# A change to a kernel

A Trainium2 kernel in Tile for eight cores. Each change is traced through the code before it is run; then its result is given, and at the end why.

## The inputs

From the reference program:

~~~python
D_MODEL = 2048
BATCH = 1
SEQ = 256
DEPTH = 2
CHUNK = 64
N_MIXERS = 2
POOL_WINDOWS = (2, 4, 8, 16)
N_POOL_GROUPS = len(POOL_WINDOWS)
POOL_GROUP_DIM = D_MODEL // N_POOL_GROUPS
HGRN_EXPAND = 128
HGRN_HEADS = D_MODEL // HGRN_EXPAND
HGRN_DK = HGRN_EXPAND
HGRN_DV = D_MODEL // HGRN_HEADS
D_FF = -(-8 * D_MODEL // (3 * 256)) * 256
N_MOD = 6
EPS = 1e-6
kernel_name = 'hybrid_pool_hgrn2_adaln_trunk'
_drawn_inputs = setup_float32
def setup_float32(seed: int = 0) -> dict:
    key = jax.random.key(0)
    ks = jax.random.split(key, 16)
    n_pool = (DEPTH + 1) // 2
    n_hgrn = DEPTH // 2
    D, G = D_MODEL, POOL_GROUP_DIM
    nrm = jax.random.normal
    f32 = jnp.float32
    return {
        'x': nrm(ks[0], (BATCH, SEQ, D), f32),
        'c': nrm(ks[1], (BATCH, D), f32),
        'norm_mix_gain': 1.0 + 0.02 * nrm(ks[2], (DEPTH, D), f32),
        'norm_ffn_gain': 1.0 + 0.02 * nrm(ks[3], (DEPTH, D), f32),
        'w_ada': 0.5 * D ** -0.5 * nrm(ks[4], (DEPTH, D, N_MOD * D), f32),
        'b_ada': 0.02 * nrm(ks[5], (DEPTH, N_MOD * D), f32),
        'pool_w': G ** -0.5 * nrm(ks[6], (n_pool, N_POOL_GROUPS, G, G), f32),
        'pool_scale': 1.0 + 0.02 * nrm(ks[7], (n_pool, D), f32),
        'hgrn_w_in': D ** -0.5 * nrm(ks[8], (n_hgrn, D, 4 * D), f32),
        'hgrn_w_out': D ** -0.5 * nrm(ks[9], (n_hgrn, D, D), f32),
        'hgrn_norm_gain': 1.0 + 0.02 * nrm(ks[10], (n_hgrn, D), f32),
        'hgrn_lb': 1.0 + 0.1 * nrm(ks[11], (DEPTH, D), f32),
        'w_ffn_in': D ** -0.5 * nrm(ks[12], (DEPTH, D, 2 * D_FF), f32),
        'w_ffn_out': D_FF ** -0.5 * nrm(ks[13], (DEPTH, D_FF, D), f32),
        'final_gain': 1.0 + 0.02 * nrm(ks[14], (D,), f32),
    }
def setup_float32(seed=0):
    import zlib
    import numpy as np
    out = dict(_drawn_inputs(seed))
    spreads = {}
    factors = {'norm_mix_gain': 5.737,
     'norm_ffn_gain': 6.68,
     'pool_scale': 8.0,
     'hgrn_norm_gain': 8.0,
     'hgrn_lb': 3.54,
     'final_gain': 2.781}
    for name, (base, spread) in spreads.items():
        noise = np.random.default_rng([zlib.crc32(name.encode()), seed]).standard_normal(out[name].shape)
        drawn = base * np.exp(spread * noise) if base else spread * noise
        out[name] = __import__('jax').numpy.asarray(drawn.astype(out[name].dtype))
    for name, factor in factors.items():
        out[name] = (out[name] * factor).astype(out[name].dtype)
    return out
def setup_inputs():
    return {k: jnp.asarray(v).astype(jnp.bfloat16) for k, v in setup_float32(0).items()}
~~~

## The kernel

This version passes the check below.

~~~python
import numpy as np
import ml_dtypes
from concourse import mybir, bass
F32 = mybir.dt.float32
BF = mybir.dt.bfloat16
ALU = mybir.AluOpType
ACT = mybir.ActivationFunctionType
AX = mybir.AxisListType
EPS = 1e-6
NL = 8
LEVELS = (64, 32, 16, 8, 4, 2, 1)
def input_shard_spec():
    return {"w_ffn_out": (None, ("core_a", "core_b", "hbm"), None)}
def _bf(a):
    return np.ascontiguousarray(a).astype(ml_dtypes.bfloat16)
def _pool_table():
    pm = np.zeros((4, 256, 256), np.float32)
    for g, w in enumerate((2, 4, 8, 16)):
        for t in range(256):
            n = min(t + 1, w)
            pm[g, t - n + 1 : t + 1, t] = 1.0 / n
            pm[g, t, t] -= 1.0
    return pm.reshape(4, 2, 128, 256).transpose(0, 2, 1, 3)
def _decay_tables():
    m = np.zeros((128, 9, 128), np.float32)
    mask = np.zeros((128, 9, 128), np.float32)
    for l, h in enumerate(LEVELS):
        for t in range(128):
            b0 = (t // (2 * h)) * 2 * h
            mid = b0 + h
            if t >= mid:
                m[mid : t + 1, 1 + l, t] = 1.0
                mask[b0:mid, 1 + l, t] = 1.0
            else:
                m[t + 1 : mid, 1 + l, t] = 1.0
    for t in range(128):
        m[t + 1 :, 0, t] = 1.0
        m[: t + 1, 8, t] = 1.0
        mask[t, 0, t] = mask[t, 8, t] = 1.0
    return m.reshape(128, 9 * 128), mask.reshape(128, 9 * 128)
def kernel(tc, ins, outs):
    import contextlib
    with contextlib.ExitStack() as ctx:
        _kernel(tc, ins, outs, ctx)
def _kernel(tc, ins, outs, ctx):
    nc = tc.nc
    V, S, T = nc.vector, nc.scalar, nc.tensor
    out = outs[0]
    ET = mybir.EngineType
    def bc(ap, n):
        return ap.unsqueeze(1).to_broadcast([ap.shape[0], n, ap.shape[1]])
    m_np, mask_np = _decay_tables()
    c_id = nc.inline_tensor(_bf(np.eye(128)), name="c_id")
    c_idf = nc.inline_tensor(np.eye(128, dtype=np.float32), name="c_idf")
    c_m = nc.inline_tensor(_bf(m_np), name="c_m")
    c_mask = nc.inline_tensor(_bf(mask_np), name="c_mask")
    c_pool = nc.inline_tensor(_bf(_pool_table()), name="c_pool")
    p_s = nc.sync.partition_id()
    p_a = nc.scalar.partition_id()
    grp_s, grp_a = p_s // 2, p_a // 2
    P = ctx.enter_context(tc.sbuf_pool(name="P", bufs=1))
    W = ctx.enter_context(tc.sbuf_pool(name="W", bufs=1))
    AD = ctx.enter_context(tc.sbuf_pool(name="AD", bufs=6))
    T2 = ctx.enter_context(tc.sbuf_pool(name="T2", bufs=2))
    T1 = ctx.enter_context(tc.sbuf_pool(name="T1", bufs=1))
    PS = ctx.enter_context(tc.psum_pool(name="PS", bufs=6))
    PX = ctx.enter_context(tc.psum_pool(name="PX", bufs=2))
    def pt(shape, dt, name):
        return P.tile(shape, dt, name=name)
    def acc(shape, name):
        return PS.tile(shape, F32, name=name, tag="acc")
    def aux(shape, name):
        return PX.tile(shape, F32, name=name, tag="aux")
    rst0 = pt([128, 8, 2], F32, "rst0")
    rsc = pt([128, 8, 2], F32, "rsc")
    rx = [[pt([128, 8, 2, 129 - h], BF, f"rx{e}{h}") for h in range(2)] for e in range(2)]
    rx.append(rx[0])
    rs = [[pt([128, 8, 1], F32, f"rs{e}{h}") for h in range(2)] for e in range(3)]
    ra = [[pt([128, 8, 2, 128], BF, f"ra{h}") for h in range(2)]] * 2
    rf = [pt([128, 8, 258], BF, f"rf{h}") for h in range(2)]
    rab = [ra[1][1][:].rearrange("p r a f -> p (r a f)")[:, 1024 * i : 1024 * i + 1024].rearrange("p (r a f) -> p r a f", r=8, a=1) for i in range(2)]
    flat = [rst0, rsc] + rx[0] + rx[1] + [t for e in rs for t in e] + ra[0] + rf
    cc = ctx.enter_context(tc.collective(replica_groups=[list(range(8))], shared_outs=[t[:] for t in flat], sems=23))
    next_sem = iter(cc.sems)
    ctx.enter_context(tc.manual_schedule(engines={ET.PE, ET.SP, ET.Activation, ET.DVE, ET.Pool}))
    def gather(dst, src):
        pat = "R p f -> S p R f" if len(dst.shape) == 3 else "R p a f -> S p R a f"
        sem = next(next_sem)
        inc = cc.remote_dma_broadcast_einops(dst[:], src[:], remote_sem=sem, repeat=pat)
        cc.wait_inc(sem, inc, acquire=[dst[:]])
    def alltoall(dst, src):
        sem = next(next_sem)
        inc = cc.remote_dma_broadcast_einops(dst[:], src[:], remote_sem=sem, rearrange="R p S a f -> S p R a f")
        cc.wait_inc(sem, inc, acquire=[dst[:]])
    idb = pt([128, 128], BF, "idb")
    idf = pt([128, 128], F32, "idf")
    onesb = pt([128, 128], BF, "onesb")
    onesf = pt([128, 128], F32, "onesf")
    mm = pt([128, 9 * 128], BF, "mm")
    mask = pt([128, 9, 128], BF, "mask")
    pm = pt([128, 2, 256], BF, "pm")
    rows_c = pt([16, 128], BF, "rows_c")
    rows_p = pt([14, 256], BF, "rows_p")
    rows_q = pt([6, 256], BF, "rows_q")
    xo = pt([128, 2, 256], BF, "xo")
    fgr = pt([128, 256], BF, "fgr")
    scr = AD.tile([128, 16, 256], BF, name="scr", tag="ada")
    xg = scr[:, 0:4, :].rearrange("p a f -> p (a f)").rearrange("p (t f) -> p t f", t=2)
    xn = scr[:, 4:8, :].rearrange("p a f -> p (a f)").rearrange("p (t f) -> p t f", t=2)
    wpool = scr[:, 8:12, :]
    dT = scr[:, 12:16, :]
    V.memset(onesb[:], 1.0)
    V.memset(onesf[:], 1.0)
    x = ins["x"]
    SL = S.dma_start
    own_a = bass.ds(p_a * 256, 256)
    SL(out=rows_c[:], in_=ins["c"][0, :].rearrange("(r f) -> r f", f=128))
    SL(out=idb[:], in_=c_id[:, :])
    SL(out=xo[:], in_=x[0, :, own_a].rearrange("(t p) f -> p t f", p=128))
    warmt = pt([128, 1], F32, "warmt")
    S.activation(warmt[:], onesf[:, 0:1], ACT.Silu)
    SL(out=rows_p[0:12, :], in_=ins["b_ada"][:, :].flatten().rearrange("(m f) -> m f", f=2048)[:, own_a])
    SL(out=rows_p[12:14, :], in_=ins["norm_mix_gain"][:, own_a])
    SL(out=pm[:], in_=c_pool[bass.ds(grp_a, 1), :, :, :].rearrange("o p t f -> p (o t) f"))
    ps = aux([128, 16], "psc")
    T.matmul(ps[:], lhsT=rows_c[:], rhs=idb[0:16, 0:16], start=True, stop=True)
    cond = pt([128, 16], BF, "cond")
    S.activation(cond[:], ps[:], ACT.Silu)
    st0 = pt([128, 2], F32, "st0")
    for t in range(2):
        junk = T1.tile([128, 256], BF, name="junk0", tag="junk0")
        S.activation(junk[:], xo[:, t, :], ACT.Square, accum_out=st0[:, t : t + 1])
    gather(rst0, st0)
    SL(out=rows_q[0:1, :], in_=ins["pool_scale"][:, own_a])
    SL(out=rows_q[1:2, :], in_=ins["hgrn_norm_gain"][:, own_a])
    SL(out=rows_q[2:4, :], in_=ins["norm_ffn_gain"][:, own_a])
    SL(out=rows_q[4:6, :], in_=ins["hgrn_lb"][:, own_a])
    SL(out=idf[:], in_=c_idf[:, :])
    DEPTH = 3
    loads = []
    def L(out, in_):
        i = nc.sync.dma_start(out=out, in_=in_)
        i = getattr(i, "ins", i)
        if len(loads) >= DEPTH:
            tc.add_manual_dep(i, loads[-DEPTH].name,
                              mybir.DependencyInfo(mybir.DependencyClass.Sync, mybir.DependencyReason.DATA), reason="bound the queue")
        loads.append(i)
    def load_sq(src, name):
        t = AD.tile([128, 16, 256], BF, name=name, tag="ada")
        for a, b in ((0, 5), (5, 10), (10, 16)):
            L(t[:, a:b, :], src[128 * a : 128 * b].rearrange("(k p) f -> p k f", p=128))
        return t
    def load_ada(l, n):
        return load_sq(ins["w_ada"][l, :, bass.ds(p_s * 256 + n * 2048, 256)], f"ada{l}{n}")
    def load_wi(l, q):
        t = W.tile([128, 2, 1408], BF, name=f"wi{l}_{q}", tag=f"wi{q}")
        src = ins["w_ffn_in"][l, q * 256 : (q + 1) * 256, :]
        def cols(c0, n):
            return src[:, bass.ds(p_s * 704 + c0, n)].rearrange("(k p) f -> p k f", p=128)
        L(t[:, :, 0:704], cols(0, 704))
        nc.sync.dma_start(out=t[:, :, 704:768], in_=cols(5632 + 640, 64))
        L(t[:, :, 768:1408], cols(5632, 640))
        return t
    wot = []
    def load_wo(l):
        wot.append(W.tile([128, 2048], BF, name=f"wot{l}", tag="wot"))
        wo = []
        for q in range(4):
            t = W.tile([128, 5, 512], BF, name=f"wo{l}_{q}", tag=f"wo{q}")
            src = ins["w_ffn_out"][l, :, q * 512 : (q + 1) * 512]
            L(t[:, 0:3, :], src[0:384, :].rearrange("(k p) f -> p k f", p=128))
            L(t[:, 3:5, :], src[384:640, :].rearrange("(k p) f -> p k f", p=128))
            if q == 0:
                L(wot[l][0:64, :], ins["w_ffn_out"][l, 640:704, :])
            wo.append(t)
        return wo
    def load_h(j):
        return load_sq(ins["hgrn_w_in"][0, :, bass.ds(p_s * 256 + 2048 * j, 256)], f"whin{j}")
    ada = {}
    L(xg, x[0, :, bass.ds(grp_s * 512, 512)].rearrange("(t p) f -> p t f", p=128))
    ada[1] = load_ada(0, 1)
    ada[2] = load_ada(0, 2)
    L(wpool, ins["pool_w"][0, bass.ds(grp_s, 1), :, bass.ds((p_s % 2) * 256, 256)].rearrange("o (k p) f -> p (o k) f", p=128))
    ada[4] = load_ada(0, 4)
    ada[3] = load_ada(0, 3)
    wi0 = [load_wi(0, q) for q in range(8)]
    wo0 = load_wo(0)
    ada[5] = load_ada(0, 5)
    ada[7] = load_ada(1, 1)
    ada[6] = load_ada(1, 0)
    whin = {1: load_h(1), 0: load_h(0)}
    L(mm[:], c_m[:, :])
    whin[2] = load_h(2)
    L(mask[:], c_mask[:, :].rearrange("p (l f) -> p l f", l=9))
    whin[3] = load_h(3)
    ada[8] = load_ada(1, 2)
    ada[10] = load_ada(1, 4)
    whout = load_sq(ins["hgrn_w_out"][0, :, bass.ds(p_s * 256, 256)], "whout")
    ada[9] = load_ada(1, 3)
    wi1 = [load_wi(1, q) for q in range(8)]
    wo1 = load_wo(1)
    ada[11] = load_ada(1, 5)
    L(fgr[:], ins["final_gain"][bass.ds(p_s * 256, 256)].partition_broadcast(128))
    modt = pt([128, 12, 2], F32, "modt")
    par = pt([128, 20, 2], F32, "par")
    def matvec(n):
        ps = aux([128, 2], f"mv{n}")
        for j in range(2):
            for k in range(16):
                T.matmul(ps[:, j : j + 1], lhsT=ada[n][:, k, j * 128 : (j + 1) * 128], rhs=cond[:, k : k + 1],
                         start=(k == 0), stop=(k == 15))
        V.tensor_add(modt[:, n, :], ps[:], par[:, n, :])
    I32 = mybir.dt.int32
    def rstd(o, i, n, w=1, E=V):
        hf = T2.tile([128, 2], F32, name="nh", tag="nh")
        a = T2.tile([128, 2], F32, name="na", tag="na")
        hf, a = hf[:, 0:w], a[:, 0:w]
        E.tensor_scalar(hf, i, 0.5 / n, 0.5 * EPS, op0=ALU.mult, op1=ALU.add)
        E.tensor_scalar(o.bitcast(I32), hf.bitcast(I32), -0.5, 0x5F3759DF - (1 << 22), op0=ALU.mult, op1=ALU.add)
        if E is V:
            for _ in range(2):
                for i in range(w):
                    c = slice(i, i + 1)
                    E.scalar_tensor_tensor(a[:, c], o[:, c], hf[:, c], o[:, c], op0=ALU.mult, op1=ALU.mult)
                for i in range(w):
                    c = slice(i, i + 1)
                    E.scalar_tensor_tensor(o[:, c], a[:, c], 1.5, o[:, c], op0=ALU.subtract, op1=ALU.mult)
            return
        for _ in range(2):
            E.tensor_tensor(a, o, o, op=ALU.mult)
            E.tensor_tensor(a, a, hf, op=ALU.mult)
            E.tensor_scalar(a, a, 1.5, None, op0=ALU.subtract)
            E.tensor_tensor(o, a, o, op=ALU.mult)
    def warm(n):
        ps = aux([128, 128], "warm")
        for i in range(n):
            T.matmul(ps[:], lhsT=onesb[:], rhs=onesb[:], start=True, stop=True)
    ps = aux([128, 2, 14], "psp")
    for s_ in range(2):
        T.matmul(ps[:, s_, :], lhsT=rows_p[:, s_ * 128 : (s_ + 1) * 128], rhs=idb[0:14, 0:14], start=True, stop=True)
    V.tensor_copy(par[:, 0:14, :].rearrange("p r s -> p s r"), ps[:])
    xT = [pt([128, 2, 256], F32, f"xT{i}") for i in range(2)] * 2
    for ct in range(2):
        ps = acc([128, 256], "psxo")
        for t in range(2):
            T.matmul(ps[:, t * 128 : (t + 1) * 128], lhsT=xo[:, t, ct * 128 : (ct + 1) * 128], rhs=idb[:], start=True, stop=True)
        V.tensor_copy(xT[0][:, ct, :], ps[:])
    matvec(1)
    s0o = pt([128, 2], F32, "s0o")
    V.scalar_tensor_tensor(s0o[:], modt[:, 1, :], 1.0, par[:, 12, :], op0=ALU.add, op1=ALU.mult)
    gather(rsc, s0o)
    ss0 = pt([128, 2], F32, "ss0")
    r0 = pt([128, 2], F32, "r0")
    V.tensor_reduce(ss0[:], rst0[:].rearrange("p r t -> p t r"), axis=AX.X, op=ALU.add)
    rstd(r0[:], ss0[:], 2048.0, 2)
    for t in range(2):
        V.tensor_scalar(xn[:, t, :], xg[:, t, :], r0[:, t : t + 1], None, op0=ALU.mult)
    warm(20)
    psd = []
    for ct in range(4):
        ps = acc([128, 256], "psd")
        for t in range(2):
            T.matmul(ps[:], lhsT=xn[:, t, ct * 128 : (ct + 1) * 128], rhs=pm[:, t, :], start=(t == 0), stop=(t == 1))
        psd.append(ps)
    s0 = pt([128, 2, 2], F32, "s0")
    S.copy(s0[:], rsc[:, bass.ds(grp_a * 2, 2), :])
    for ct in range(4):
        V.tensor_scalar(dT[:, ct, :], psd[ct][:], s0[:, ct // 2, ct % 2 : ct % 2 + 1], None, op0=ALU.mult)
    ps = aux([128, 2, 6], "psq")
    for s_ in range(2):
        T.matmul(ps[:, s_, :], lhsT=rows_q[:, s_ * 128 : (s_ + 1) * 128], rhs=idb[0:6, 0:6], start=True, stop=True)
    V.tensor_copy(par[:, 14:20, :].rearrange("p r s -> p s r"), ps[:])
    matvec(2)
    g0 = pt([128, 2], F32, "g0")
    V.tensor_mul(g0[:], modt[:, 2, :], par[:, 14, :])
    for ot in range(2):
        ps = acc([128, 256], "psy")
        for ct in range(4):
            T.matmul(ps[:], lhsT=wpool[:, ct, ot * 128 : (ot + 1) * 128], rhs=dT[:, ct, :], start=(ct == 0), stop=(ct == 3))
        V.scalar_tensor_tensor(xT[1][:, ot, :], ps[:], g0[:, ot : ot + 1], xT[0][:, ot, :], op0=ALU.mult, op1=ALU.add)
    def scale_of(n, gain):
        s_ = pt([128, 2], F32, f"scale{n}")
        V.scalar_tensor_tensor(s_[:], modt[:, n, :], 1.0, par[:, gain, :], op0=ALU.add, op1=ALU.mult)
        return s_
    def send_x(e, xt, s_, shn, h):
        sl = slice(h * 128, h * 128 + 128)
        pay = T1.tile([128, 2, 129 - h], BF, name=f"pay{e}{h}", tag=f"pay{h}")
        for ct in range(2):
            V.tensor_scalar(pay[:, ct, 0:128], xt[:, ct, sl], s_[:, ct : ct + 1], None, op0=ALU.mult)
        if h == 0:
            V.tensor_copy(pay[:, :, 128], modt[:, shn, :])
        gather(rx[e][h], pay)
        sq = T1.tile([128, 2, 128], BF, name="sq", tag=f"sq{h}")
        S.activation(sq[:], xt[:, :, sl], ACT.Square)
        def stats():
            ps = aux([128, 1], "psst")
            for ct in range(2):
                T.matmul(ps[:], lhsT=sq[:, ct, :], rhs=onesb[:, 0:1], start=(ct == 0), stop=(ct == 1))
            stt = T1.tile([128, 1], F32, name=f"stt{e}{h}", tag=f"stt{h}")
            V.tensor_copy(stt[:], ps[:])
            gather(rs[e][h], stt)
        return stats
    def rstat(e, h):
        r = pt([128, 1], F32, f"r{e}{h}")
        sr = pt([128, 1], F32, f"sr{e}{h}")
        E = V if (e, h) in ((0, 0), (0, 1), (1, 0), (2, 1)) else nc.gpsimd
        rv = rs[e][h][:].rearrange("p r o -> p (r o)")
        if E is V:
            V.tensor_reduce(sr[:], rv, axis=AX.X, op=ALU.add)
        else:
            t4 = T2.tile([128, 4], F32, name="t4", tag="t4")
            E.tensor_tensor(t4[:], rv[:, 0:4], rv[:, 4:8], op=ALU.add)
            E.tensor_tensor(t4[:, 0:2], t4[:, 0:2], t4[:, 2:4], op=ALU.add)
            E.tensor_tensor(sr[:], t4[:, 0:1], t4[:, 1:2], op=ALU.add)
        rstd(r[:], sr[:], 2048.0, 1, E)
        dg = T1.tile([128, 128], F32, name="dg", tag=f"dg{h}")
        E.tensor_scalar(dg[:], idf[:], r[:], None, op0=ALU.mult)
        return dg
    def rbcast(dg, h):
        ps = aux([128, 128], "psR")
        T.matmul(ps[:], lhsT=onesf[:], rhs=dg[:], start=True, stop=True)
        R = T1.tile([128, 128], F32, name=f"R{h}", tag=f"R{h}")
        S.copy(R[:], ps[:])
        return R
    class Ffn:
        def __init__(self, l, e, wi, wo):
            self.l, self.e, self.wi, self.wo = l, e, wi, wo
            self.bias = pt([128, 6, 2], F32, f"bias{l}")
            self.u, self.R, self.ps, self.snd = {}, {}, {}, {}
            self.late = None
        def start(self, h):
            if h == 0:
                nc.gpsimd.memset(wot[self.l][64:128, :].bitcast(F32), 0.0)
            self.u[h] = T2.tile([128, 6, 128], BF, name=f"u{self.l}{h}", tag="et")
            V.memset(self.u[h][64:128, 5, :], 0.0)
        def bank(self, h, j):
            n = 129 - h
            self.ps[h, j] = acc([128, 2, n] if j < 5 else [128, n], f"psf{h}")
        def mms(self, h, j, k0, k1, first=True):
            ps = self.ps[h, j]
            for k in range(k0, k1):
                rhs = rx[self.e][h][:, k // 2, k % 2, :]
                w = self.wi[k // 2][:, k % 2, :]
                if j < 5:
                    for ab in range(2):
                        T.matmul(ps[:, ab, :], lhsT=w[:, ab * 768 + j * 128 : ab * 768 + j * 128 + 128], rhs=rhs, start=(k == 0 and ab == 0 and first), stop=(k == 15 and ab == 1), skip_group_check=True)
                else:
                    T.matmul(ps[:], lhsT=w[:, 640:768], rhs=rhs, start=(k == 0 and first), stop=(k == 15), skip_group_check=True)
        def evac(self, h, j):
            ps, R, bias, u = self.ps[h, j], self.R[h], self.bias, self.u[h]
            m = 128 if j < 5 else 64
            t = T2.tile([128, 2, 128], F32, name="tf", tag="tf")
            if j < 5:
                if h == 0:
                    V.tensor_copy(bias[:, j, :], ps[:, :, 128])
                V.tensor_tensor(t[:], ps[:, :, 0:128], bc(R[:], 2), op=ALU.mult)
            else:
                for ab in range(2):
                    lo = 64 * ab
                    if h == 0:
                        V.tensor_copy(bias[0:64, 5, ab : ab + 1], ps[lo : lo + 64, 128:129])
                    V.tensor_tensor(t[0:64, ab, :], ps[lo : lo + 64, 0:128], R[lo : lo + 64, :], op=ALU.mult)
            sg = T2.tile([128, 128], F32, name="sg", tag="sg")
            S.activation(sg[0:m], t[0:m, 0, :], ACT.Silu, bias=bias[0:m, j, 0:1])
            self.flush()
            self.late = lambda: V.scalar_tensor_tensor(u[0:m, j, :], t[0:m, 1, :], bias[0:m, j, 1:2], sg[0:m], op0=ALU.add, op1=ALU.mult)
        def flush(self):
            if self.late:
                self.late()
                self.late = None
        def tile(self, h, j):
            self.bank(h, j)
            self.mms(h, j, 0, 16)
        def out(self, h, q, mid=None, act=None):
            self.flush()
            if q == 0:
                self.snd[h] = T1.tile([128, 8, 2, 128], BF, name=f"snd{self.l}{h}", tag="snd")
            ps = acc([128, 4, 128], f"pso{h}")
            u = self.u[h]
            for o in range(4):
                for k in range(4):
                    T.matmul(ps[:, o, :], lhsT=self.wo[q][:, k, o * 128 : (o + 1) * 128], rhs=u[:, k, :], start=(k == 0 and o == 0), stop=False, skip_group_check=True)
            if mid:
                mid()
            for o in range(4):
                c0 = q * 512 + o * 128
                T.matmul(ps[:, o, :], lhsT=self.wo[q][:, 4, o * 128 : (o + 1) * 128], rhs=u[:, 4, :], start=False, stop=False, skip_group_check=True)
                T.matmul(ps[:, o, :], lhsT=wot[self.l][:, c0 : c0 + 128], rhs=u[:, 5, :], start=False, stop=True, skip_group_check=True)
            dst = self.snd[h][:, 2 * q : 2 * q + 2, :, :].rearrange("p a b f -> p (a b) f")
            if act is None:
                act = q % 2 == 1
            if act:
                S.copy(dst, ps[:])
            else:
                V.tensor_copy(dst, ps[:])
            if q == 3:
                alltoall(ra[self.l][h], self.snd[h])
        def out_ct(self, h, ct, r0, r1, act):
            self.flush()
            if ct == 0 and r0 == 0:
                self.snd[h] = T1.tile([128, 2, 8, 1, 128], BF, name=f"snd{self.l}{h}", tag="snd")
            ps = acc([128, r1 - r0, 128], f"pso{h}")
            u = self.u[h]
            for r in range(r0, r1):
                c0 = (2 * r + ct) * 128
                for k in range(5):
                    T.matmul(ps[:, r - r0, :], lhsT=self.wo[c0 // 512][:, k, c0 % 512 : c0 % 512 + 128], rhs=u[:, k, :], start=(k == 0), stop=False)
                T.matmul(ps[:, r - r0, :], lhsT=wot[self.l][:, c0 : c0 + 128], rhs=u[:, 5, :], start=False, stop=True)
            dst = self.snd[h][:, ct, r0:r1, 0, :]
            if act:
                S.copy(dst, ps[:])
            else:
                V.tensor_copy(dst, ps[:])
            if r1 == 8:
                alltoall(rab[ct], self.snd[h][:, ct])
    def ffn_red(h, xi, xo_, g_):
        ps = aux([128, 2, 128], f"psr{h}")
        for s_ in range(8):
            T.matmul(ps[:], lhsT=idb[:], rhs=ra[0][h][:, s_, :, :], start=(s_ == 0), stop=(s_ == 7))
        sl = slice(h * 128, h * 128 + 128)
        for ct in range(2):
            V.scalar_tensor_tensor(xo_[:, ct, sl], ps[:, ct, :], g_[:, ct : ct + 1], xi[:, ct, sl], op0=ALU.mult, op1=ALU.add)
    matvec(4)
    sf0 = scale_of(4, 16)
    matvec(3)
    stats = [send_x(0, xT[1], sf0, 3, h) for h in range(2)]
    for s_ in stats:
        s_()
    warm(20)
    f0 = Ffn(0, 0, wi0, wo0)
    dgs = [rstat(0, h) for h in range(2)]
    f0.start(0)
    f0.start(1)
    b0 = acc([128, 3, 129], "psf0")
    f0.ps[0, 0], f0.ps[0, 5] = b0[:, 0:2], b0[:, 2]
    for j in range(1, 5):
        f0.bank(0, j)
    pair = [aux([128, 2, 2, 128], "pair"), acc([128, 2, 2, 128], "pair1")]
    for j in range(4):
        f0.ps[1, j] = pair[j // 2][:, j % 2]
    for q in range(8):
        for j in (0, 5, 1, 2, 3, 4):
            f0.mms(0, j, 2 * q, 2 * q + 2, first=(j != 5))
            if q == 7 and j:
                if j == 5:
                    f0.evac(0, 0)
                f0.evac(0, j)
        if q >= 1:
            for j in range(4):
                f0.mms(1, j, 0 if q == 1 else 2 * q, 2 * q + 2, first=(j % 2 == 0))
        if q == 2:
            f0.R = {h: rbcast(dgs[h], h) for h in range(2)}
    for j in range(4):
        f0.evac(1, j)
    f0.tile(1, 4)
    f0.evac(1, 4)
    for q in range(4):
        f0.out(0, q)
    f0.tile(1, 5)
    f0.evac(1, 5)
    matvec(5)
    matvec(7)
    sm1 = scale_of(7, 13)
    f0.out(1, 0)
    ffn_red(0, xT[1], xT[2], modt[:, 5, :])
    matvec(6)
    stats = send_x(1, xT[2], sm1, 6, 0)
    f0.out(1, 1, stats)
    dg = rstat(1, 0)
    hb = pt([128, 4, 2], F32, "hb")
    hbh = pt([128, 4, 2], F32, "hbh")
    hbn = pt([128, 2], F32, "hbn")
    omh = pt([128, 2], F32, "omh")
    lbh = pt([128, 2], F32, "lbh")
    hng = pt([128, 2], F32, "hng")
    tiny = pt([128, 1], F32, "tiny")
    V.memset(tiny[:], 1e-30)
    dlb = pt([128, 2], F32, "dlb")
    V.tensor_sub(dlb[:], par[:, 19, :], par[:, 18, :])
    S.activation(dlb[:], dlb[:], ACT.Tanh, scale=0.5)
    V.tensor_scalar(omh[:], dlb[:], -0.25, 0.25, op0=ALU.mult, op1=ALU.add)
    V.tensor_scalar(lbh[:], dlb[:], 0.25, 0.75, op0=ALU.mult, op1=ALU.add)
    V.tensor_scalar(hng[:], par[:, 15, :], 0.5, None, op0=ALU.mult)
    kc = pt([128, 2, 128], BF, "kc")
    vts = [pt([128, 2, 128], BF, f"vt{h}") for h in range(2)]
    class Mix:
        def __init__(self, h):
            self.h, self.ps, self.z = h, {}, {}
            self.cross = 7 * h
        def proj(self, j, mid=None):
            ps = self.ps[j] = acc([128, 2, 129 - self.h], f"psh{self.h}")
            for hd in range(2):
                if mid and hd == 1:
                    mid()
                for k in range(16):
                    T.matmul(ps[:, hd, :], lhsT=whin[j][:, k, hd * 128 : (hd + 1) * 128], rhs=rx[1][self.h][:, k // 2, k % 2, :],
                             start=(k == 0), stop=(k == 15))
        def hbias(self, j):
            if self.h == 0:
                V.tensor_copy(hb[:, j, :], self.ps[j][:, :, 128])
                if j in (1, 3):
                    V.tensor_scalar(hbh[:, j, :], hb[:, j, :], 0.5, None, op0=ALU.mult)
                if j == 3:
                    V.tensor_mul(hbn[:], hb[:, 3, :], hng[:])
        def zed(self, j):
            if j != 1:
                self.hbias(j)
            z = self.z[j] = T1.tile([128, 2, 128], F32, name=f"z{j}", tag=f"z{j}")
            V.tensor_tensor(z[:], self.ps[j][:, :, 0:128], bc(self.R[:], 2), op=ALU.mult)
        def tanh(self, o, j):
            for hd in range(2):
                S.activation(o[:, hd, :], self.z[j][:, hd, :], ACT.Tanh, scale=0.5, bias=hbh[:, j, hd : hd + 1])
        def gate(self):
            self.zed(1)
            ef = T1.tile([128, 2, 128], F32, name="ef", tag="ef")
            self.tanh(ef, 1)
            for hd in range(2):
                V.tensor_scalar(ef[:, hd, :], ef[:, hd, :], omh[:, hd : hd + 1], lbh[:, hd : hd + 1], op0=ALU.mult, op1=ALU.add)
            self.lf = self.z[1]
            S.activation(self.lf[:], ef[:], ACT.Ln, bias=tiny[:])
            S.activation(warmt[:], onesf[:, 0:1], ACT.Exp)
            self.kb = T2.tile([128, 2, 128], BF, name="kb", tag="kb")
            V.tensor_scalar(self.kb[:], ef[:], -1.0, 1.0, op0=ALU.mult, op1=ALU.add)
        def qin(self):
            self.zed(0)
            self.qb = T2.tile([128, 2, 128], BF, name="qb", tag="qb")
            for hd in range(2):
                S.activation(self.qb[:, hd, :], self.z[0][:, hd, :], ACT.Identity, bias=hb[:, 0, hd : hd + 1])
        def vin(self):
            self.zed(2)
            self.vtb = T2.tile([128, 2, 128], BF, name="vtb", tag="vtb")
            for hd in range(2):
                S.activation(self.vtb[:, hd, :], self.z[2][:, hd, :], ACT.Identity, bias=hb[:, 2, hd : hd + 1])
        def vtrans(self):
            pv = aux([128, 2, 128], "pv")
            for hd in range(2):
                T.matmul(pv[:, hd, :], lhsT=self.vtb[:, hd, :], rhs=idb[:], start=True, stop=True)
            V.tensor_copy(vts[self.h][:], pv[:])
        def decay(self):
            hi = T1.tile([128, 2, 128], BF, name="hi", tag="hi")
            lo = T1.tile([128, 2, 128], BF, name="lo", tag="lo")
            ps2 = aux([128, 2, 128], "psl")
            for hd in range(2):
                T.transpose(ps2[:, hd, :], self.lf[:, hd, :], idf[:])
            V.tensor_copy(hi[:], ps2[:])
            V.tensor_sub(lo[:], ps2[:], hi[:])
            self.hl = (hi, lo)
        def decay2(self):
            self.et = []
            for hd in range(2):
                et = T2.tile([128, NL, 128], BF, name="et", tag="et")
                for b in range(2):
                    pe = acc([128, 512], "pe")
                    for i, w_ in enumerate(self.hl):
                        T.matmul(pe[:], lhsT=w_[:, hd, :], rhs=mm[:, 128 * self.h + 512 * b : 128 * self.h + 512 * b + 512], start=(i == 0), stop=(i == 1))
                    S.activation(et[:, 4 * b : 4 * b + 4, :].rearrange("p a f -> p (a f)"), pe[:], ACT.Exp)
                self.et.append(et)
        def outgate(self):
            self.zed(3)
            self.eg = T1.tile([128, 2, 128], F32, name="eg", tag="eg")
            self.tanh(self.eg, 3)
        def outgate2(self):
            self.gz, self.sg = self.z[3], self.eg
            for hd in range(2):
                S.activation(self.gz[:, hd, :], self.z[3][:, hd, :], ACT.Identity, scale=hng[:, hd : hd + 1], bias=hbn[:, hd : hd + 1])
        def outgate3(self):
            V.scalar_tensor_tensor(self.sg[:], self.eg[:], 1.0, self.gz[:], op0=ALU.add, op1=ALU.mult)
        def keys(self, hd):
            et = self.et[hd]
            if hd == 0:
                self.sm, self.sab, self.ke, self.qe, self.pss = [], [], [], [], {}
            ke = T2.tile([128, NL, 128], BF, name="ke", tag="ke")
            V.tensor_tensor(ke[:], et[:], bc(self.kb[:, hd, :], NL), op=ALU.mult)
            qe = T2.tile([128, NL, 128], BF, name="qe", tag="qe")
            V.tensor_tensor(qe[:], et[:], bc(self.qb[:, hd, :], NL), op=ALU.mult)
            self.ke.append(ke)
            self.qe.append(qe)
            if self.h == 0:
                V.tensor_copy(kc[:, hd, :], ke[:, self.cross, :])
        def scores(self, hd):
            ke, qe = self.ke[hd], self.qe[hd]
            self.pss[hd] = [acc([128, 4, 128], "pss") for b in range(2)]
            for l in range(8):
                pe = self.pss[hd][l // 4]
                if l != self.cross:
                    T.matmul(pe[:, l % 4, :], lhsT=ke[:, l, :], rhs=qe[:, l, :], start=True, stop=True)
                else:
                    T.matmul(pe[:, l % 4, :], lhsT=self.kb[:, hd, :], rhs=self.qb[:, hd, :], start=True, stop=True)
            if self.h == 1:
                pab = aux([128, 128], "pab")
                T.matmul(pab[:], lhsT=kc[:, hd, :], rhs=qe[:, 7, :], start=True, stop=True)
                sab = T2.tile([128, 128], BF, name="sab", tag="sab")
                S.copy(sab[:], pab[:])
                self.sab.append(sab)
        def masks(self, hd):
            sm = T2.tile([128, NL, 128], BF, name="sm", tag="sm")
            for b in range(2):
                V.tensor_tensor(sm[:, 4 * b : 4 * b + 4, :], self.pss[hd][b][:], mask[:, self.h + 4 * b : self.h + 4 * b + 4, :], op=ALU.mult)
            self.sm.append(sm)
        def mix(self):
            po = self.po = acc([128, 2, 128], f"po{self.h}")
            for hd in range(2):
                for l in range(8):
                    T.matmul(po[:, hd, :], lhsT=self.sm[hd][:, l, :], rhs=vts[self.h][:, hd, :], start=(l == 0), stop=(l == 7 and self.h == 0))
                if self.h == 1:
                    T.matmul(po[:, hd, :], lhsT=self.sab[hd][:], rhs=vts[0][:, hd, :], start=False, stop=True)
            ssn = self.ssn = T2.tile([128, 2], F32, name="ssn", tag="ssn")
            for hd in range(2):
                so = T1.tile([128, 128], F32, name="so", tag="so")
                S.activation(so[:], po[:, hd, :], ACT.Square, accum_out=ssn[:, hd : hd + 1])
        def norm(self):
            rn = T2.tile([128, 2], F32, name="rn", tag="rn")
            rstd(rn[:], self.ssn[:], 128.0, 2)
            self.on = T1.tile([128, 2, 128], BF, name="on", tag="on")
            for hd in range(2):
                S.activation(self.on[:, hd, :], self.po[:, hd, :], ACT.Copy, scale=rn[:, hd : hd + 1])
        def send(self):
            pn = aux([128, 2, 128], "pn")
            for hd in range(2):
                T.matmul(pn[:, hd, :], lhsT=self.on[:, hd, :], rhs=idb[:], start=True, stop=True)
            og8 = T1.tile([128, 258], BF, name=f"og{self.h}", tag=f"og{self.h}")
            V.memset(og8[:, 256:258], 0.0)
            V.tensor_tensor(og8[:, 0:256].rearrange("p (a f) -> p a f", a=2), pn[:], self.sg[:], op=ALU.mult)
            gather(rf[self.h], og8)
    def w_out(h):
        sl = slice(h * 128, h * 128 + 128)
        ps = aux([128, 2, 128], "pw")
        for ct in range(2):
            for k in range(16):
                T.matmul(ps[:, ct, :], lhsT=whout[:, k, ct * 128 : (ct + 1) * 128], rhs=rf[h][:, k // 2, (k % 2) * 128 : (k % 2) * 128 + 128], start=(k == 0), stop=(k == 15))
        for ct in range(2):
            V.scalar_tensor_tensor(xT[3][:, ct, sl], ps[:, ct, :], modt[:, 8, ct : ct + 1], xT[2][:, ct, sl], op0=ALU.mult, op1=ALU.add)
    A, B = Mix(0), Mix(1)
    f0.out(1, 2, act=False)
    f0.out(1, 3, act=False)
    A.proj(1)
    A.hbias(1)
    A.R = rbcast(dg, 0)
    A.gate()
    A.proj(0, A.decay)
    A.qin()
    A.decay2()
    A.keys(0)
    A.proj(2, lambda: ffn_red(1, xT[1], xT[2], modt[:, 5, :]))
    A.scores(0)
    stats = send_x(1, xT[2], sm1, 6, 1)
    A.keys(1)
    A.masks(0)
    matvec(8)
    A.scores(1)
    stats()
    dg = rstat(1, 1)
    A.vin()
    A.masks(1)
    A.proj(3, A.vtrans)
    A.outgate()
    A.mix()
    matvec(10)
    sf1 = scale_of(10, 17)
    A.outgate2()
    A.norm()
    A.outgate3()
    B.proj(1)
    B.R = rbcast(dg, 1)
    A.send()
    B.gate()
    B.proj(0)
    B.qin()
    B.proj(2, B.decay)
    B.vin()
    matvec(9)
    B.decay2()
    B.keys(0)
    w_out(0)
    stats = send_x(2, xT[3], sf1, 9, 0)
    B.keys(1)
    B.vtrans()
    B.scores(0)
    B.masks(0)
    B.scores(1)
    stats()
    B.masks(1)
    B.proj(3)
    B.outgate()
    B.mix()
    dgf = pt([128, 2, 128], BF, "dgf")
    f1 = Ffn(1, 2, wi1, wo1)
    ssf = pt([128, 2, 2], F32, "ssf")
    def final_sum(h, ct):
        sl = slice(h * 128, h * 128 + 128)
        ps = aux([128, 128], "psfin")
        T.matmul(ps[:], lhsT=xT[3][:, ct, sl], rhs=idf[:], start=True, stop=False)
        for s_ in range(8):
            T.matmul(ps[:], lhsT=rab[ct][:, s_, 0, :] if h else ra[1][h][:, s_, ct, :], rhs=dgf[:, ct, :], start=False, stop=(s_ == 7))
        if ct == 0:
            payf[h] = T1.tile([128, 258], BF, name=f"payf{h}", tag=f"og{h}")
        junk = T1.tile([128, 128], BF, name="junkf", tag="junk0")
        S.activation(junk[:], ps[:], ACT.Square, accum_out=ssf[:, h, ct : ct + 1])
        V.tensor_mul(payf[h][:, 128 * ct : 128 * ct + 128], ps[:], fgr[:, 128 * ct : 128 * ct + 128])
    payf = {}
    def final_send(h):
        pay = payf[h]
        V.tensor_add(pay[:, 256:257], ssf[:, h, 0:1], ssf[:, h, 1:2])
        V.scalar_tensor_tensor(pay[:, 257:258], ssf[:, h, 0:1], ssf[:, h, 1:2], pay[:, 256:257], op0=ALU.add, op1=ALU.subtract)
        gather(rf[h], pay)
    epst = pt([128, 1], F32, "epst")
    V.memset(epst[:], EPS)
    def finish(h):
        rr = pt([128, 1], F32, f"rr{h}")
        ss = pt([128, 1], F32, f"ss{h}")
        V.tensor_reduce(ss[:], rf[h][:, :, 256:258], axis=AX.XY, op=ALU.add)
        S.activation(ss[:], ss[:], ACT.Sqrt, bias=epst[:], scale=1.0 / 2048.0)
        V.reciprocal(rr[:], ss[:])
        of = AD.tile([128, 16, 256], BF, name=f"of{h}", tag="ada")
        for i, q in enumerate((nc.sync, nc.scalar)):
            V.tensor_scalar(of[:, 4 * i : 4 * i + 4, :], rf[h][:, 4 * i : 4 * i + 4, 0:256], rr[:], None, op0=ALU.mult)
            q.dma_start(out=out[0, h * 128 : (h + 1) * 128, 1024 * i : 1024 * i + 1024], in_=of[:, 4 * i : 4 * i + 4, :].rearrange("p r f -> p (r f)"))
    f1.start(0)
    for j in range(5):
        f1.bank(0, j)
    def part(q0, q1):
        for q in range(q0, q1):
            for j in range(5):
                f1.mms(0, j, 2 * q, 2 * q + 2)
    part(0, 1)
    B.outgate2()
    B.norm()
    S.activation(warmt[:], onesf[:, 0:1], ACT.Silu)
    B.outgate3()
    part(1, 2)
    B.send()
    dg = rstat(2, 0)
    part(2, 6)
    w_out(1)
    stats = send_x(2, xT[3], sf1, 9, 1)
    f1.R[0] = rbcast(dg, 0)
    part(6, 7)
    stats()
    for j in range(5):
        f1.mms(0, j, 14, 16)
        f1.evac(0, j)
    f1.tile(0, 5)
    f1.evac(0, 5)
    f1.flush()
    dg = rstat(2, 1)
    f1.start(1)
    f1.tile(1, 0)
    f1.tile(1, 1)
    f1.out(0, 0)
    f1.R[1] = rbcast(dg, 1)
    f1.evac(1, 0)
    f1.evac(1, 1)
    for q in range(1, 4):
        f1.out(0, q)
    for j in range(2, 6):
        f1.tile(1, j)
        f1.evac(1, j)
    matvec(11)
    f1.flush()
    S.activation(warmt[:], onesf[:, 0:1], ACT.Sqrt)
    for ct in range(2):
        V.tensor_scalar(dgf[:, ct, :], idf[:], modt[:, 11, ct : ct + 1], None, op0=ALU.mult)
    f1.out_ct(1, 0, 0, 4, True)
    f1.out_ct(1, 0, 4, 8, False)
    final_sum(0, 0)
    final_sum(0, 1)
    final_send(0)
    f1.out_ct(1, 1, 0, 4, True)
    f1.out_ct(1, 1, 4, 6, True)
    f1.out_ct(1, 1, 6, 8, False)
    finish(0)
    final_sum(1, 0)
    warm(20)
    final_sum(1, 1)
    final_send(1)
    finish(1)
~~~

## The check

Each version is built for the chip and then run in the instruction-level simulator with its race detector on. The run must end, and the outputs must be finite and agree with the reference within bounds. A version can fail by a data race, a semaphore race, a deadlock, NaN or inf, wrong values, a read of memory that it has not written, or a refusal by the build. The simulator fills memory that was never written with NaN and refuses most reads of bytes that still belong to an earlier tile. Tile gives a tile its slot at its first write; tiles of one tag take their slots in the order in which the code first writes them, while other ready work may be reordered; a deadlock over slots is found when the kernel is built. The race detector takes semaphore waits and drains, with what follows from them, as order. Queue order serves between TensorE's matmuls and transposes, except in the row-tile case below; on another engine it does not order a compute instruction's write after an earlier compute instruction's read, whatever the distance. It also counts as data races, when nothing orders them, two engines on one PSUM bank and 32-partition quadrant, reads included; two matmuls from different row tiles of one tiling mode into one bank and quadrant; and two Pool instructions in which different Q7 cores both read or both write the same 16 partitions, the cores being counted from each operand's start partition. A wait on an engine's compute instruction covers its earlier compute instructions. Most reads of SBUF or PSUM bytes last written under another tensor's name are refused, padding included.

## Change 1, to the kernel above

~~~diff
--- before.py
+++ after.py
@@ -116,7 +116,6 @@
     own_a = bass.ds(p_a * 256, 256)
     SL(out=rows_c[:], in_=ins["c"][0, :].rearrange("(r f) -> r f", f=128))
     SL(out=idb[:], in_=c_id[:, :])
-    SL(out=xo[:], in_=x[0, :, own_a].rearrange("(t p) f -> p t f", p=128))
     warmt = pt([128, 1], F32, "warmt")
     S.activation(warmt[:], onesf[:, 0:1], ACT.Silu)
     SL(out=rows_p[0:12, :], in_=ins["b_ada"][:, :].flatten().rearrange("(m f) -> m f", f=2048)[:, own_a])
@@ -127,6 +126,7 @@
     cond = pt([128, 16], BF, "cond")
     S.activation(cond[:], ps[:], ACT.Silu)
     st0 = pt([128, 2], F32, "st0")
+    S.copy(xo[:], xg[:, :, bass.ds((p_a % 2) * 256, 256)])
     for t in range(2):
         junk = T1.tile([128, 256], BF, name="junk0", tag="junk0")
         S.activation(junk[:], xo[:, t, :], ACT.Square, accum_out=st0[:, t : t + 1])
@@ -135,7 +135,6 @@
     SL(out=rows_q[1:2, :], in_=ins["hgrn_norm_gain"][:, own_a])
     SL(out=rows_q[2:4, :], in_=ins["norm_ffn_gain"][:, own_a])
     SL(out=rows_q[4:6, :], in_=ins["hgrn_lb"][:, own_a])
-    SL(out=idf[:], in_=c_idf[:, :])
     DEPTH = 3
     loads = []
     def L(out, in_):
@@ -189,6 +188,7 @@
     ada[7] = load_ada(1, 1)
     ada[6] = load_ada(1, 0)
     whin = {1: load_h(1), 0: load_h(0)}
+    L(idf[:], c_idf[:, :])
     L(mm[:], c_m[:, :])
     whin[2] = load_h(2)
     L(mask[:], c_mask[:, :].rearrange("p (l f) -> p l f", l=9))
@@ -231,7 +231,7 @@
             E.tensor_tensor(a, a, hf, op=ALU.mult)
             E.tensor_scalar(a, a, 1.5, None, op0=ALU.subtract)
             E.tensor_tensor(o, a, o, op=ALU.mult)
-    def warm(n):
+    def warm(n, aux=aux):
         ps = aux([128, 128], "warm")
         for i in range(n):
             T.matmul(ps[:], lhsT=onesb[:], rhs=onesb[:], start=True, stop=True)
@@ -448,7 +448,7 @@
         if q >= 1:
             for j in range(4):
                 f0.mms(1, j, 0 if q == 1 else 2 * q, 2 * q + 2, first=(j % 2 == 0))
-        if q == 2:
+        if q == 4:
             f0.R = {h: rbcast(dgs[h], h) for h in range(2)}
     for j in range(4):
         f0.evac(1, j)
@@ -632,12 +632,13 @@
             V.scalar_tensor_tensor(xT[3][:, ct, sl], ps[:, ct, :], modt[:, 8, ct : ct + 1], xT[2][:, ct, sl], op0=ALU.mult, op1=ALU.add)
     A, B = Mix(0), Mix(1)
     f0.out(1, 2, act=False)
-    f0.out(1, 3, act=False)
     A.proj(1)
     A.hbias(1)
     A.R = rbcast(dg, 0)
     A.gate()
-    A.proj(0, A.decay)
+    A.proj(0)
+    f0.out(1, 3, act=False)
+    A.decay()
     A.qin()
     A.decay2()
     A.keys(0)
@@ -645,15 +646,17 @@
     A.scores(0)
     stats = send_x(1, xT[2], sm1, 6, 1)
     A.keys(1)
-    A.masks(0)
-    matvec(8)
-    A.scores(1)
-    stats()
+    def mid_a():
+        stats()
+        A.scores(1)
+    A.proj(3, mid_a)
     dg = rstat(1, 1)
     A.vin()
+    A.masks(0)
+    A.vtrans()
     A.masks(1)
-    A.proj(3, A.vtrans)
     A.outgate()
+    matvec(8)
     A.mix()
     matvec(10)
     sf1 = scale_of(10, 17)
@@ -671,25 +674,26 @@
     matvec(9)
     B.decay2()
     B.keys(0)
+    B.keys(1)
     w_out(0)
     stats = send_x(2, xT[3], sf1, 9, 0)
-    B.keys(1)
     B.vtrans()
     B.scores(0)
+    B.scores(1)
     B.masks(0)
-    B.scores(1)
-    stats()
+    B.proj(3, lambda: stats())
     B.masks(1)
-    B.proj(3)
     B.outgate()
     B.mix()
     dgf = pt([128, 2, 128], BF, "dgf")
     f1 = Ffn(1, 2, wi1, wo1)
     ssf = pt([128, 2, 2], F32, "ssf")
-    def final_sum(h, ct):
+    def final_sum(h, ct, fill=None):
         sl = slice(h * 128, h * 128 + 128)
         ps = aux([128, 128], "psfin")
         T.matmul(ps[:], lhsT=xT[3][:, ct, sl], rhs=idf[:], start=True, stop=False)
+        if fill:
+            fill()
         for s_ in range(8):
             T.matmul(ps[:], lhsT=rab[ct][:, s_, 0, :] if h else ra[1][h][:, s_, ct, :], rhs=dgf[:, ct, :], start=False, stop=(s_ == 7))
         if ct == 0:
@@ -770,7 +774,6 @@
     f1.out_ct(1, 1, 6, 8, False)
     finish(0)
     final_sum(1, 0)
-    warm(20)
-    final_sum(1, 1)
+    final_sum(1, 1, lambda: warm(20, acc))
     final_send(1)
     finish(1)
~~~

### Trace

1. The hunks, in order.
 - Hunk 1 removes `SL(out=xo[:], ...)`, the only load of `xo` (SBUF, 128x2x256 bf16).
 - Hunk 2 adds `S.copy(xo[:], xg[:, :, bass.ds((p_a % 2) * 256, 256)])` just after `st0 = pt(...)`.
 - Hunks 3 and 4 move the `idf` load from the ACT queue to the SP `L` chain, after `whin[0]`.
 - Hunk 5 gives `warm` an allocator argument.
 - Hunk 6 moves `rbcast` in the f0 loop from q == 2 to q == 4 (aux banks, tags `R0`, `R1`).
 - Hunk 7 moves `f0.out(1, 3)` behind `A.proj(0)` and takes `A.decay` out of the middle of the projection.
 - Hunk 8 rearranges A: `proj(3)` comes earlier, with `stats` and `scores(1)` inside it, and `masks`, `vtrans` and `matvec(8)` come later.
 - Hunk 9 rearranges B: `keys(1)` and `scores(1)` come earlier, and `stats` runs inside `proj(3)`.
 - Hunks 9 and 10 add `fill` to `final_sum` and put `warm(20, acc)` inside the last one.

2. Hunks 1 and 2, index and shape. `xg` is `scr[:, 0:4, :]` seen as `[128, 2, 512]`. Its load brings columns `grp_s * 512` to +512, with `grp_s = p_s // 2`. Core 5 has grp 2, columns 1024 to 1535; `p_a % 2` is 1, so the slice 256 to 511 is columns 1280 to 1535, which equals `5 * 256`. Core 0 gets 0 to 255. The token split `(t p)` is the same as that of the removed load. The values would be right, the output is `[128, 2, 256]` bf16, and an ACT copy from SBUF to SBUF with an ACT-held offset is an ordinary operand.

3. Who writes `xg` before this copy? `scr = AD.tile(...)` only makes the tile. The lines between it and the copy are: the memsets of `onesb` and `onesf`; `SL` loads of `rows_c`, `idb`, `rows_p` and `pm`; the `warmt` activation; the `psc` matmul; `cond`. None has `scr`, `xg`, `xn`, `wpool` or `dT` as its output.

4. Where is `xg` loaded? The line is `L(xg, x[0, :, bass.ds(grp_s * 512, 512)]...)`, after `ada = {}`. That stands after the definitions of `L`, `load_sq`, `load_ada`, `load_wi`, `load_wo` and `load_h`. `L` itself is defined after `gather(rst0, st0)`. The diff moves no part of it, so in code order the load comes after the copy.

5. Could the dependency run the other way, with the copy waiting for the later DMA? Tile records accesses as the instructions are traced. At the copy, `scr` has no earlier writer, so there is no read-after-write edge to make. When the `L(xg, ...)` DMA is traced later, it finds a previous reader, so its edge is write-after-read: the load must wait for the copy. The order is therefore the reverse of the one needed, and reordering cannot help. The copy reads 2x256 bf16 per partition of bytes that nobody has written. Worse, the tile has no first write at that point, and a slot comes with the first write. This suspicion does not close: it is a read of memory never written, on every core.

6. What follows from the values, if the read went through? Fresh SBUF is NaN, so `xo` would be NaN, `st0` from Square would be NaN, and `gather(rst0, st0)` would send it everywhere; `xT[0]` comes from `xo` as well. The unwritten read is the origin and comes before any NaN in an output.

7. Hunks 3 and 4: is `idf` written before its first reader? The first readers are `E.tensor_scalar(dg[:], idf[:], ...)` in `rstat(0, h)` and later `T.transpose(..., idf[:])`, all traced after the `L(idf...)` line. Slots: the six `ada` slots go to scr, 1, 2, 4, 3, 5. Then ada7 needs ada1, ada6 needs ada2, whin1 needs scr and whin0 needs ada4, whose last reader is `matvec(4)`. That stands before `rstat(0, 0)`, so the load ahead of `idf` does not depend on `idf`. No cycle arises here.

8. Hunk 6. At q == 4 the aux pool holds `pair` in one of its two slots. `psR` takes the other, and the second `psR` follows the first `S.copy`. `f0.R` is first read in `evac` at q == 7, so the dictionary exists in time.

9. Hunk 7. `f0.out(1, 3)` still precedes `A.decay2`, so `u` of half 1 (tag `et`) has had its last reader before the second `et` tile is asked for. The acc banks in use are `ps[1]`, `ps[0]` and one `pso`. The `alltoall` still comes before `ffn_red(1, ...)`, which reads `ra[0][1]`.

10. Hunk 8, banks. Open at the middle of `A.proj(3, mid_a)`: `ps[2]` one, `pss[0]` two, `ps[3]` one, `pss[1]` two, six of six. `A.vin` then reads `ps[2]`, and `A.masks(0)` and `A.masks(1)` free four more before `A.mix` asks for `po`. The aux `psst` in `stats()` is a different pool. `vts[0]` is written by `vtrans` before `mix`, and `keys(1)` precedes `scores(1)`. It fits exactly.

11. Hunk 9, B. `vin` has read `ps[2]` before the scores. `scores(0)` and `scores(1)` hold four banks and `proj(3)` a fifth; `ke` and `qe` have two slots each, and A's were last read in A's scores. The `lambda: stats()` is called inside `proj`, when `stats` is still the one from `send_x(2, ..., 0)`. `kc` comes from A's `keys`.

12. Hunks 5 and 10. `warm(20, acc)` opens an acc bank while `psfin` is open in an aux bank. A `first_mm` clears bits only in its own 2 KiB bank, as the Trainium skill's PSUM page states, so the open group in `psfin` keeps its bits.

13. Weighing. The rescheduling hunks close. The copy into `xo` stands ahead of the only load of `xg`, with no edge that could hold it back; this is certain on every schedule and lies almost at the start of the kernel. The forecast is a refusal for a read of memory never written, with NaN in the output as the less likely label and a refusal by the build over a slotless tile behind it.

Verdict before the run: it reads memory that it has not written, or goes out of bounds (chance of passing: 3 in 100).

### Result

The version read memory that it had not written, or went out of bounds.

~~~text
concourse.bass_interp.WorkerFailure: Worker process crashed during simulation: 1 (exit code 1), 2 (exit code 1), 4 (exit code 1), 6 (exit code 1), 7 (exit code 1), 8 (exit code 1)
Worker 1 raised RuntimeError: Attempt to read data for sbuf tensor scr_152 (id: 34) accessed memory that's uninitialized
(The other workers' errors are in this exception's `raised`, and on stderr.)
~~~

## Trying a fix

Step 5 found this fault: the message's `scr_152` is the tile behind `xg`, which the copy into `xo` reads before its load is traced. The copy, with `Square` and `gather(rst0, st0)`, must follow `L(xg, ...)`; moving these few lines leaves the load chain and its helper alone.

~~~diff
--- before.py
+++ after.py
@@ -127,9 +127,4 @@
     S.activation(cond[:], ps[:], ACT.Silu)
     st0 = pt([128, 2], F32, "st0")
-    S.copy(xo[:], xg[:, :, bass.ds((p_a % 2) * 256, 256)])
-    for t in range(2):
-        junk = T1.tile([128, 256], BF, name="junk0", tag="junk0")
-        S.activation(junk[:], xo[:, t, :], ACT.Square, accum_out=st0[:, t : t + 1])
-    gather(rst0, st0)
     SL(out=rows_q[0:1, :], in_=ins["pool_scale"][:, own_a])
     SL(out=rows_q[1:2, :], in_=ins["hgrn_norm_gain"][:, own_a])
@@ -178,4 +173,9 @@
     ada = {}
     L(xg, x[0, :, bass.ds(grp_s * 512, 512)].rearrange("(t p) f -> p t f", p=128))
+    S.copy(xo[:], xg[:, :, bass.ds((p_a % 2) * 256, 256)])
+    for t in range(2):
+        junk = T1.tile([128, 256], BF, name="junk0", tag="junk0")
+        S.activation(junk[:], xo[:, t, :], ACT.Square, accum_out=st0[:, t : t + 1])
+    gather(rst0, st0)
     ada[1] = load_ada(0, 1)
     ada[2] = load_ada(0, 2)
~~~

The load now writes `xg` before the copy is traced, so the copy waits for it, and every reader of `xo` and `rst0` still follows. The `scr` slot gains one early reader, which waits only for that load. `gather(rst0, st0)` remains the first exchange. The main risk is a second fault in the rescheduled halves: the mixer A section reaches six `acc` banks of six, but `A.vin` and the masks release banks before `po`. A pass is likely. Chance of passing: 87 in 100.

The patched version passed the check.

The run confirms that the moved lines clear the refusal and that the whole patched version passes; it was not run on a chip. The patch cures the fault: the copy reads loaded data. It keeps every hunk and gives up only the early place of the copy, `Square` and first `gather`, now behind the `rows_q` loads on the ACT queue. Issuing the `xg` load earlier was another place to mend. No run tested a rescheduling hunk alone.

## Why change 1 failed

Dependencies follow the order of the trace: a load traced after a read of the same bytes can only be held behind it, as a write after a read. The check refuses most reads of bytes that nothing has written, this copy's among them.

In the kernel before the change `xo` had its own load, and `xg` was first read by the `xn` scaling, after its load. A chip would compute wrong values as well, since `xo` feeds both `st0` and `xT[0]` and would hold whatever SBUF held (not run).

The trace in hindsight. Steps 3 to 5 decided it, and they hold.

Step 10 recounts correctly: six of six banks are open, `A.vin` releases `ps[2]`, the two masks release the four `pss` banks, and `A.outgate` releases `ps[3]`, all before `A.mix` asks for `po`.

Step 7's slot order recounts correctly: scr, 1, 2, 4, 3, 5. The patched version keeps the later hunks and passes, which settles the bank and slot doubts of steps 7 to 12 for the check only.

To carry over. When a change replaces a load by a copy out of another tile, find that tile's own load and check that it is traced before the copy; Tile makes no edge from a write that comes later in the code.
